# Landing places for raw weight units in the side buffer during the feed-forward weight stream

A Trainium2 kernel in Tile, reviewed for correctness before it was run.

## The reference

~~~python
import math
import jax, jax.numpy as jnp
from jax import lax
import numpy as np
D_MODEL = 1024
BATCH = 1
SEQ = 512
DEPTH = 1
N_MIXERS = 2
N_ATTN_LAYERS = (DEPTH + N_MIXERS - 1) // N_MIXERS
N_SSM_LAYERS = DEPTH // N_MIXERS
ATTN_HEAD_DIM = 64
ATTN_HEADS = D_MODEL // ATTN_HEAD_DIM
Q_BLOCK = 128
SSM_EXPAND = 2
SSM_D_INNER = SSM_EXPAND * D_MODEL
SSM_HEAD_DIM = 64
SSM_HEADS = SSM_D_INNER // SSM_HEAD_DIM
SSM_GROUPS = 8
SSM_STATE = 128
SSM_CONV = 4
SSM_CHUNK = 128
SSM_XBC = SSM_D_INNER + 2 * SSM_GROUPS * SSM_STATE
FFN_DIM = 2816
FFN_CONV = 3
PLE_DIM = 256
LN_EPS = 1e-5
RMS_EPS = 1e-5
DEEPNORM_ALPHA = (2 * DEPTH) ** 0.25
DEEPNORM_BETA = (8 * DEPTH) ** -0.25
kernel_name = "fox_ssd_interleaved_deepnorm_trunk"
def layer_norm(x, g, b):
    xf = x.astype(jnp.float32)
    mu = jnp.mean(xf, axis=-1, keepdims=True)
    var = jnp.mean(jnp.square(xf - mu), axis=-1, keepdims=True)
    return ((xf - mu) * lax.rsqrt(var + LN_EPS) * g + b).astype(x.dtype)
def causal_dwconv(u, w, b):
    K = w.shape[0]
    S = u.shape[1]
    up = jnp.pad(u, ((0, 0), (K - 1, 0), (0, 0)))
    out = b
    for k in range(K):
        out = out + up[:, k:k + S] * w[k]
    return out
def fox_mixer(x, w_in, b_f, w_out):
    Bsz, S, _ = x.shape
    H, Dh = ATTN_HEADS, ATTN_HEAD_DIM
    proj = x @ w_in
    q, k, v, f_logit = jnp.split(proj, [D_MODEL, 2 * D_MODEL, 3 * D_MODEL], axis=-1)
    q = q.reshape(Bsz, S, H, Dh).transpose(0, 2, 1, 3)
    k = k.reshape(Bsz, S, H, Dh).transpose(0, 2, 1, 3)
    v = v.reshape(Bsz, S, H, Dh).transpose(0, 2, 1, 3)
    log_f = jax.nn.log_sigmoid(f_logit.astype(jnp.float32) + b_f)
    c = jnp.cumsum(log_f, axis=1).transpose(0, 2, 1)
    nb = S // Q_BLOCK
    qb = q.reshape(Bsz, H, nb, Q_BLOCK, Dh).transpose(2, 0, 1, 3, 4)
    cqb = c.reshape(Bsz, H, nb, Q_BLOCK).transpose(2, 0, 1, 3)
    kpos = jnp.arange(S)
    scale = 1.0 / math.sqrt(Dh)
    def block(args):
        qi, cqi, bi = args
        s = jnp.einsum('bhqd,bhkd->bhqk', qi, k).astype(jnp.float32) * scale
        s = s + cqi[..., None] - c[:, :, None, :]
        qpos = bi * Q_BLOCK + jnp.arange(Q_BLOCK)
        s = jnp.where(kpos[None, :] <= qpos[:, None], s, -jnp.inf)
        pr = jax.nn.softmax(s, axis=-1)
        return jnp.einsum('bhqk,bhkd->bhqd', pr.astype(v.dtype), v)
    o = lax.map(block, (qb, cqb, jnp.arange(nb)))
    o = o.transpose(1, 0, 3, 2, 4).reshape(Bsz, S, D_MODEL)
    return o @ w_out
def ssd_scan(xh, dt, A, Bm, Cm):
    Bsz, S = xh.shape[0], xh.shape[1]
    G, R, P, N, Q = SSM_GROUPS, SSM_HEADS // SSM_GROUPS, SSM_HEAD_DIM, SSM_STATE, SSM_CHUNK
    nc = S // Q
    def to_chunks(t):
        return jnp.moveaxis(t.reshape((Bsz, nc, Q) + t.shape[2:]), 1, 0)
    xc = to_chunks(xh.reshape(Bsz, S, G, R, P))
    dtc = to_chunks(dt.reshape(Bsz, S, G, R))
    Bc = to_chunks(Bm)
    Cc = to_chunks(Cm)
    A_g = A.reshape(G, R)
    tri = jnp.tril(jnp.ones((Q, Q), dtype=bool))[None, :, :, None, None]
    def step(state, inp):
        x_, dt_, B_, C_ = inp
        acum = jnp.cumsum(dt_ * A_g, axis=1)
        seg = acum[:, :, None] - acum[:, None, :]
        L = jnp.exp(jnp.where(tri, seg, -jnp.inf))
        CB = jnp.einsum('btgn,bsgn->btsg', C_, B_)
        y_intra = jnp.einsum('btsg,btsgr,bsgr,bsgrp->btgrp', CB, L, dt_, x_)
        y_inter = jnp.einsum('btgn,bgrpn,btgr->btgrp', C_, state, jnp.exp(acum))
        w_end = jnp.exp(acum[:, -1:] - acum) * dt_
        new_state = state * jnp.exp(acum[:, -1])[..., None, None] + \
            jnp.einsum('bsgn,bsgr,bsgrp->bgrpn', B_, w_end, x_)
        return new_state, (y_intra + y_inter).astype(jnp.float32)
    state0 = jnp.zeros((Bsz, G, R, P, N), jnp.float32)
    _, y = lax.scan(step, state0, (xc, dtc, Bc, Cc))
    return jnp.moveaxis(y, 0, 1).reshape(Bsz, S, SSM_HEADS, P)
def ssd_mixer(x, w_in, conv_w, conv_b, dt_bias, A_log, D_skip, norm_w, w_out):
    Bsz, S, _ = x.shape
    GN = SSM_GROUPS * SSM_STATE
    proj = x @ w_in
    z, xBC, dt_raw = jnp.split(proj, [SSM_D_INNER, SSM_D_INNER + SSM_XBC], axis=-1)
    xBC = jax.nn.silu(causal_dwconv(xBC, conv_w, conv_b))
    xs, Bm, Cm = jnp.split(xBC, [SSM_D_INNER, SSM_D_INNER + GN], axis=-1)
    dt = jax.nn.softplus(dt_raw.astype(jnp.float32) + dt_bias)
    A = -jnp.exp(A_log.astype(jnp.float32))
    xh = xs.reshape(Bsz, S, SSM_HEADS, SSM_HEAD_DIM)
    y = ssd_scan(xh, dt, A,
                 Bm.reshape(Bsz, S, SSM_GROUPS, SSM_STATE),
                 Cm.reshape(Bsz, S, SSM_GROUPS, SSM_STATE))
    y = y + D_skip[:, None] * xh
    y = y.reshape(Bsz, S, SSM_D_INNER) * jax.nn.silu(z.astype(jnp.float32))
    yg = y.reshape(Bsz, S, SSM_GROUPS, SSM_D_INNER // SSM_GROUPS)
    yg = yg * lax.rsqrt(jnp.mean(jnp.square(yg), axis=-1, keepdims=True) + RMS_EPS)
    y = yg.reshape(Bsz, S, SSM_D_INNER) * norm_w
    return y.astype(x.dtype) @ w_out
def conv_ffn(x, w_up, conv_w, conv_b, w_down):
    u, g = jnp.split(x @ w_up, [FFN_DIM], axis=-1)
    g = causal_dwconv(g, conv_w, conv_b)
    return (jax.nn.gelu(g, approximate=False) * u) @ w_down
def setup_inputs(seed: int = 0) -> dict:
    key = jax.random.key(seed)
    ks = iter(jax.random.split(key, 40))
    def nrm(shape, scale):
        return jax.random.normal(next(ks), shape, jnp.float32) * scale
    D, H = D_MODEL, ATTN_HEADS
    NA, NB = N_ATTN_LAYERS, N_SSM_LAYERS
    beta = DEEPNORM_BETA
    x = nrm((BATCH, SEQ, D), 1.0)
    p = nrm((DEPTH, BATCH, SEQ, PLE_DIM), 1.0)
    attn_w_in = nrm((NA, D, 3 * D + H), D ** -0.5)
    attn_w_in = attn_w_in.at[:, :, 2 * D:3 * D].multiply(beta)
    attn_b_f = jax.random.uniform(next(ks), (NA, H), jnp.float32, 1.0, 6.0)
    attn_w_out = nrm((NA, D, D), beta * D ** -0.5)
    ssm_in_dim = 2 * SSM_D_INNER + 2 * SSM_GROUPS * SSM_STATE + SSM_HEADS
    ssm_w_in = nrm((NB, D, ssm_in_dim), D ** -0.5)
    ssm_conv_w = nrm((NB, SSM_CONV, SSM_XBC), SSM_CONV ** -0.5)
    ssm_conv_b = nrm((NB, SSM_XBC), 0.02)
    dt0 = jnp.exp(jax.random.uniform(next(ks), (NB, SSM_HEADS), jnp.float32,
                                     math.log(1e-3), math.log(1e-1)))
    ssm_dt_bias = dt0 + jnp.log(-jnp.expm1(-dt0))
    ssm_A_log = jnp.log(jax.random.uniform(next(ks), (NB, SSM_HEADS), jnp.float32, 1.0, 16.0))
    ssm_D = 1.0 + nrm((NB, SSM_HEADS), 0.1)
    ssm_norm_w = 1.0 + nrm((NB, SSM_D_INNER), 0.05)
    ssm_w_out = nrm((NB, SSM_D_INNER, D), beta * SSM_D_INNER ** -0.5)
    ln_mix_g = 1.0 + nrm((DEPTH, D), 0.05)
    ln_mix_b = nrm((DEPTH, D), 0.02)
    ffn_w_up = nrm((DEPTH, D, 2 * FFN_DIM), D ** -0.5)
    ffn_conv_w = nrm((DEPTH, FFN_CONV, FFN_DIM), FFN_CONV ** -0.5)
    ffn_conv_b = nrm((DEPTH, FFN_DIM), 0.02)
    ffn_w_down = nrm((DEPTH, FFN_DIM, D), beta * FFN_DIM ** -0.5)
    ln_ffn_g = 1.0 + nrm((DEPTH, D), 0.05)
    ln_ffn_b = nrm((DEPTH, D), 0.02)
    ple_w_proj = nrm((DEPTH, PLE_DIM, D), beta * PLE_DIM ** -0.5)
    ple_w_gate = nrm((DEPTH, D, D), D ** -0.5)
    ple_b_gate = nrm((DEPTH, D), 0.02)
    return {"x": x, "p": p,
            "attn_w_in": attn_w_in, "attn_b_f": attn_b_f, "attn_w_out": attn_w_out,
            "ssm_w_in": ssm_w_in, "ssm_conv_w": ssm_conv_w, "ssm_conv_b": ssm_conv_b,
            "ssm_dt_bias": ssm_dt_bias, "ssm_A_log": ssm_A_log, "ssm_D": ssm_D,
            "ssm_norm_w": ssm_norm_w, "ssm_w_out": ssm_w_out,
            "ln_mix_g": ln_mix_g, "ln_mix_b": ln_mix_b,
            "ffn_w_up": ffn_w_up, "ffn_conv_w": ffn_conv_w, "ffn_conv_b": ffn_conv_b,
            "ffn_w_down": ffn_w_down, "ln_ffn_g": ln_ffn_g, "ln_ffn_b": ln_ffn_b,
            "ple_w_proj": ple_w_proj, "ple_w_gate": ple_w_gate, "ple_b_gate": ple_b_gate}
def reference(x, p, attn_w_in, attn_b_f, attn_w_out, ssm_w_in, ssm_conv_w, ssm_conv_b,
              ssm_dt_bias, ssm_A_log, ssm_D, ssm_norm_w, ssm_w_out, ln_mix_g, ln_mix_b,
              ffn_w_up, ffn_conv_w, ffn_conv_b, ffn_w_down, ln_ffn_g, ln_ffn_b,
              ple_w_proj, ple_w_gate, ple_b_gate):
    for i in range(DEPTH):
        j = i // N_MIXERS
        if i % N_MIXERS == 0:
            mix = fox_mixer(x, attn_w_in[j], attn_b_f[j], attn_w_out[j])
        else:
            mix = ssd_mixer(x, ssm_w_in[j], ssm_conv_w[j], ssm_conv_b[j], ssm_dt_bias[j],
                            ssm_A_log[j], ssm_D[j], ssm_norm_w[j], ssm_w_out[j])
        x = layer_norm(DEEPNORM_ALPHA * x + mix, ln_mix_g[i], ln_mix_b[i])
        ffn = conv_ffn(x, ffn_w_up[i], ffn_conv_w[i], ffn_conv_b[i], ffn_w_down[i])
        x = layer_norm(DEEPNORM_ALPHA * x + ffn, ln_ffn_g[i], ln_ffn_b[i])
        gate = jax.nn.sigmoid(x @ ple_w_gate[i] + ple_b_gate[i])
        x = x + gate * (p[i] @ ple_w_proj[i])
    return x
_drawn_inputs = setup_inputs
def setup_inputs(seed=0):
    import zlib
    import numpy as np
    out = dict(_drawn_inputs(seed))
    spreads = {}
    factors = {'ln_mix_b': 2.848, 'ffn_conv_b': 8.0, 'ln_ffn_b': 3.073, 'ple_b_gate': 24.513}
    for name, (base, spread) in spreads.items():
        noise = np.random.default_rng([zlib.crc32(name.encode()), seed]).standard_normal(out[name].shape)
        drawn = base * np.exp(spread * noise) if base else spread * noise
        out[name] = __import__('jax').numpy.asarray(drawn.astype(out[name].dtype))
    for name, factor in factors.items():
        out[name] = (out[name] * factor).astype(out[name].dtype)
    return out
~~~

## The kernel before

This version gave wrong values:

~~~text
output 0 (1, 512, 1024): relative error 1.085e-01 (under 2e-2 is asked for); farthest at (0, 294, 77): 0.45513564348220825 for -0.8100851774215698
~~~

Parts that the change does not touch are left out, as marked.

~~~python
import itertools
import math
from contextlib import ExitStack
import concourse.bass as bass
import concourse.tile as tile
from concourse import mybir
from concourse._compat import with_exitstack
F32 = mybir.dt.float32
F32R = mybir.dt.float32r
BF16 = mybir.dt.bfloat16
AF = mybir.ActivationFunctionType
ALU = mybir.AluOpType
AX = mybir.AxisListType.X
P = 128
S = 512
D = 1024
H = 16
DH = 64
F = 2816
PLE = 256
NT = S // P
KD = D // P
NF = F // P
PAIRS = (range(0, 3), range(3, 6), range(6, 9))
REST = range(18, 22)
CHUNKS = (None,) + ((1,) * 8 + (0, 1, 2, 1),) * 2 + ((1, 1, 2, 1, 2, 2, 2, 1),)
UP_PAIRS = (1, 2, 3, 4, 5, 6, 7, 8, 9)
KEPT = (1, 3, 4, 5, 6)
IN_DRAM = (7, 8)
BESIDE = {2: (0, 2, 3), 3: (0, 2, 3), 4: (0, 2, 3), 5: (0, 2), 6: (0, 2, 3), 7: (0, 2), 8: (0, 2, 3),
          9: (0, 2, 3), 10: (0, 2)}
DMA_PAIRS = (1, 2)
APART = (1, 2, 3, 4, 5, 6, 7, 8, 9)
HALF = S // 2
ALPHA = 2.0 ** 0.25
EPS = 1e-5
SCALE = 1.0 / math.sqrt(DH)
NEG = -1.0e30
BIG = 3.0e38
UNIT = 1024
WARM = 14
V_HEADS = ((0, 7), (7, 5), (12, 4))
OUT_FIRST = {14: (0, 1), 15: (2, 3), 16: (4,), 17: (5, 6)}
RAW_BUFS = 4
COPIES = (2, 3)
COPIES_LATE = (5, 7, 9, 11)
BANKS = ("six", "six", "two", "six", "six", "six", "two", "six")
SPLIT_BUFS = 5
PT = ((0, 896, 512), (128, 512, 384), (256, 256, 256), (256, 0, 256))
PT_N = 1408
class Weights:
# ... lines 52 to 59 left out
    def load_to(self, i):
        while self.loaded < min(i, len(self.units)):
# ... lines 62 to 64 left out
            else:
                t = self.pool.tile([P, UNIT], F32, tag="raw", name=f"raw{self.loaded}", bufs=RAW_BUFS)
# ... lines 67 to 81 left out
    def cut_to(self, i):
        while self.cut < min(i, len(self.units)):
            self.load_to(self.cut + 1)
            self.make(self.cut)
            self.make(self.cut + 1)
            src, n, inner, make, home, by_dma = self.units[self.cut]
            t = self.raw.pop(self.cut)
            behind = ExitStack()
            if home is not None:
                hi, lo, first = home()
                behind.enter_context(self.tc.issue_after(first))
            else:
                hi, lo = [self.pool.tile([P, UNIT], F32R, tag=g, name=f"{g}{self.cut}", bufs=SPLIT_BUFS)
                          for g in ("whi", "wlo")]
            c = 0
            for piece in [t[:, :n]] if make is None else self.pieces.pop(self.cut):
                e = c + piece.shape[-1]
                self.nc.scalar.activation(hi[:, c:e], piece, AF.Copy)
                if by_dma:
                    self.nc.scalar.activation(lo[:, c:e], piece, AF.Copy, scale=-1.0)
                    self.nc.gpsimd.dma_start(lo[:, c:e].rearrange("p (a b) -> p a b", b=inner), src,
                                             accum_op=ALU.add)
                else:
                    self.nc.vector.tensor_sub(lo[:, c:e], piece, hi[:, c:e].bitcast(F32))
                c = e
            behind.close()
            self.parts[self.cut] = (hi, lo)
            self.cut += 1
    def get(self, i, ahead=1):
        self.cut_to(i + 1 + ahead)
        raw = [u for u in range(self.cut, len(self.units)) if u not in self.more]
        self.load_to(raw[RAW_BUFS - 1] if len(raw) >= RAW_BUFS else len(self.units))
        return self.parts[i]
@with_exitstack
def trunk_layer(ctx: ExitStack, tc: tile.TileContext, xT, x2d, pT, w0, wqk, wv1, wv2, bf, wo, wup, cwb,
                wdn, wpl, wg, bg, gm, bm, gf, bff, out):
    nc = tc.nc
    def three(ps, whi, wlo, xhi, xlo, start, stop, weights_move=False, lo_first=False, on=False):
        pairs = ((wlo, xhi), (whi, xlo), (whi, xhi)) if lo_first else ((whi, xhi), (whi, xlo), (wlo, xhi))
        for n, (w, x) in enumerate(pairs):
            lhsT, rhs = (x, w) if weights_move else (w, x)
            nc.tensor.matmul(ps, lhsT, rhs, start=start and n == 0, stop=stop and n == 2,
                             skip_group_check=on)
    base = ctx.enter_context(tc.tile_pool(name="base", bufs=1))
    psum = ctx.enter_context(tc.tile_pool(name="psum", bufs=6, space=bass.MemoryType.PSUM))
    turns = itertools.cycle(BANKS)
    def bank(name, tag=None):
        tag = tag or next(turns)
        return psum.tile([P, 512], F32, tag=tag, name=name, bufs={"six": 6, "two": 2}[tag])
    def half_rows(w, k0, n, cols):
        return w[k0 * P:(k0 + n) * P, cols * 512:(cols + 1) * 512].rearrange("(k p) c -> p k c", p=P)
    W = Weights(tc, base)
    wv = (None, wv1, wv2)
    u_v, u_qk = {}, [None]
    def add_v(n, pieces):
        k0, w = 0, wv[n].shape[1]
        for c in pieces:
            src = wv[n][k0 * P:(k0 + c) * P, :].rearrange("(k p) c -> p k c", p=P)
            u = W.add(src, n=c * w, inner=w)
            for j in range(c):
                u_v[n, k0 + j] = u, slice(j * w, j * w + w)
            k0 += c
    VF = V_HEADS[0][1] * DH + H
    u_0 = [W.add([(w0[0, :, VF:], 2 * P, nc.scalar)], n=2 * P), W.add(w0[0, :, :VF], n=VF)]
    u_0 += [W.add(w0[k], n=VF + 2 * P) for k in range(1, KD)]
    add_v(1, (2, 3, 3))
    add_v(2, (4, 4))
    for m in range(1, KD):
        u_qk.append([W.add(wqk[m - 1, s], inner=P) for s in range(2)])
    u_o = [[W.add(half_rows(wo, 2 * j, 2, n), inner=512) for j in range(4)] for n in range(2)]
    aside = []
    def side(i):
        return aside[0][:, i, :]
    def t12(b11, i, op=nc.vector.tensor_sub):
        def make(t):
            if t is None:
                to = side(i)
                if len(b11.shape) == 3:
                    to = to.rearrange("p (a b) -> p a b", b=P)
                nc.sync.dma_start(to, b11)
                return None
            t1, t2 = t[:, :512], side(i)
            op(t1, t1, t2)
            op(t2, t[:, 512:], t1)
            return [t1, t2]
        return make
    def t3(t):
        if t is None:
            return None
        nc.vector.tensor_sub(t[:, :512], t[:, 512:], t[:, :512])
        return [t]
    def up_t3(t):
        if t is None:
            return None
        nc.vector.tensor_add(t[:, :512], t[:, 512:], t[:, :512])
        return [t]
    def t4(i, n=2, op=nc.vector.tensor_sub):
        def make(t):
            if t is None:
                return None
            v = t[:, :n * 512]
            op(v, v, aside[0][:, i:i + n, :].rearrange("p a b -> p (a b)"))
            return [v]
        return make
    def down_units(part):
        def b_rows(j, k0, n, cols):
            return half_rows(wdn, 2 * j + k0, n, cols)
        js = PAIRS[part]
        return [(b_rows(j, 0, 2, 0), UNIT, None) for j in js] + \
            [(b_rows(j, 0, 2, 1), UNIT, t12(wdn[2 * j * P:(2 * j + 1) * P, 0:512], i))
             for i, j in enumerate(js)] + \
            [(b_rows(j, 0, 2, 1), UNIT, t3) for j in js] + \
            [([(b_rows(j, 1, 1, 0), 512) for j in js[:2]], UNIT, t4(0)), None,
             (b_rows(js[2], 1, 1, 0), 512, t4(2, 1))]
    def up_units(j):
        f0, f1 = 2 * j, 2 * j + 1
        if j in KEPT + IN_DRAM:
            return (lambda q: W.add(wup[f0, 1 - q], inner=P, by_dma=j in DMA_PAIRS),
                    lambda q: W.add(kept[j, q][:, 0:4:3, :], inner=512),
                    lambda q: W.add([(kept[j, q][:, 2, :], 512), (wup[f1, 1 - q][:, 4:], 512)]),
                    lambda q: W.add([(kept[j, i][:, 1, :], 512) for i in range(2)]))
        def unit(f, q, make=None):
            return W.add(wup[f, 1 - q], inner=P, make=make, by_dma=make is None and j in DMA_PAIRS)
        add = nc.vector.tensor_add
        return (lambda q: unit(f0, q), lambda q: unit(f1, q, t12(wup[f0, 1 - q][:, :4], 3 + q, add)),
                lambda q: unit(f1, q, up_t3),
                lambda q: W.add([(wup[f0, 1 - i][:, 4:], 512) for i in range(2)], make=t4(3, op=add)))
    dram = ctx.enter_context(tc.tile_pool(name="dram", bufs=1, space=bass.MemoryType.DRAM))
    kept = {(j, q): dram.tile([P, 4, 512], F32, name=f"kept{j}_{q}")
            for j in KEPT + IN_DRAM for q in range(2)}
    gq = {f"t{n}": dram.tile([P, 4, 512], F32, name=f"gt{n}") for n in range(1, 5)}
    steps = itertools.cycle(range(16, 32))
    def quad(g, k, n):
        src = gq[g] if g in gq else half_rows(wg, 4 * int(g[1]) - 4, 4, int(g[2]) - 1)
        return src[:, k:k + n, :]
    def gate_copies():
        for to, src in (("t1", "b11"), ("t2", "b22"), ("t4", "b21"), ("t3", "b22")):
            for k in (0, 2):
                seen = yield
                with tc.issue_after(nc.gpsimd.tensor_copy(small[:, 48:49], seen).ins):
                    nc.gpsimd.dma_start(quad(to, k, 2), quad(src, k, 2))
        yield
    def up_copies():
        for j in IN_DRAM:
            for q in range(2):
                for n in range(2):
                    queue = nc.sync if j == IN_DRAM[0] else nc.gpsimd
                    queue.dma_start(kept[j, q][:, 2 * n:2 * n + 2, :].rearrange("p a (k b) -> p (a k) b", b=P),
                                    wup[2 * j + n, 1 - q])
                    yield
    def sums_beside():
        def blocks(j):
            for to, src in ((0, None), (2, None), (3, 0), (1, 3)):
                for q in range(2):
                    t = kept[j, q]
                    if src is None:
                        yield (t[:, to, :].rearrange("p (k b) -> p k b", b=P),
                               wup[2 * j + 1, 1 - q][:, 2 * to:2 * to + 4])
                    else:
                        yield t[:, to, :], t[:, src, :]
        def gates():
            for to, src in (("t1", "b12"), ("t2", "t1"), ("t4", "t2"), ("t3", "b12")):
                for k in range(4):
                    yield quad(to, k, 1), quad(src, k, 1)
        seen = yield
        for to, src in itertools.chain(*[blocks(j) for j in IN_DRAM], gates()):
            m = next(steps)
            nc.scalar.activation(small[:, m:m + 1], zeros[:, :1] if seen is None else seen, AF.Copy)
            with tc.issue_after(nc.gpsimd.tensor_copy(small[:, m + 32:m + 33], small[:, m:m + 1]).ins):
                nc.gpsimd.dma_start(to, src, accum_op=ALU.add)
            seen = yield
    u_up, u_dn = {}, [[] for _ in PAIRS]
    for part in range(4):
        fs = range(6 * part, min(6 * part + 6, NF))
        todo = down_units(part - 1) if part else []
        for i in range(2 * len(fs)):
            f, q = fs[i // 2], i % 2
            j, n = f // 2, i % 4
            if j in UP_PAIRS:
                stages = up_units(j)
                for st, sq in (((0, 0),), ((0, 1),), ((1, 0), (1, 1)), ((2, 0), (2, 1)))[n]:
                    u_up[j, st, sq] = stages[st](sq)
            else:
                u_up[f, q] = W.add(wup[f, 1 - q], inner=P, by_dma=j in DMA_PAIRS)
            for _ in range(CHUNKS[part][i] if part else 0):
                if todo:
                    more = todo.pop(0)
                    if more is None:
                        u_dn[part - 1].append((u_dn[part - 1][-1][0], 512))
                    else:
                        src, c, make = more
                        u_dn[part - 1].append((W.add(src, n=c, inner=512, make=make), 0))
            if j in UP_PAIRS and n == 3:
                u_up[j, 3, 0] = u_up[j, 3, 1] = stages[3](0)
        assert not todo
    def spare(u, n):
        W.more[u] = lambda: aside[0][:, n:n + 2, :].rearrange("p a b -> p (a b)")
    u = u_up[0, 1] + 5
    while u < len(W.units):
        spare(u, 5)
        both = u_up[2, 3, 0] < u + 3 < u_up[9, 1, 0] - 5
        if both:
            spare(u + 3, 3)
        u += 6 if both else 5
    u_r = [[W.add(half_rows(wdn, k, 2, n), inner=512) for k in REST[::2]] for n in range(2)]
    extra, last_cut = [], []
    def apart(i):
        return lambda: [t[:, i] for t in extra] + [last_cut[0]]
    u_p = W.add(pT.rearrange("(k p) t -> p k t", p=P), inner=S, home=apart(0))
    u_pl = [W.add(half_rows(wpl, 0, 2, n), inner=512, home=apart(1 + n)) for n in range(2)]
    u_g = {}
    for g in ("b11", "b21", "t1", "t2", "b22", "t3", "t4"):
        src = gq[g] if g in gq else half_rows(wg, 4 * int(g[1]) - 4, 4, int(g[2]) - 1)
        u_g[g] = [W.add(src[:, 2 * j:2 * j + 2, :]) for j in range(2)]
    tiles = (2, 3, 0, 1)
    tz = tiles[-1]
    tl = slice(tz * P, tz * P + P)
    u_p1 = W.add(pT.rearrange("(k p) t -> p k t", p=P)[:, :, tl], n=2 * P, inner=P)
    u_pl1 = W.add(half_rows(wpl, 0, 2, 0), inner=512)
    zeros = base.tile([P, P], F32, name="zeros")
    nc.vector.memset(zeros, 0.0)
    idle = nc.const_aps.tensor(1.0, [P, 1], BF16)
    warm = bank("warm")
    for _ in range(WARM):
        nc.tensor.matmul(warm[:, :256], idle.to_broadcast([P, P]), idle.to_broadcast([P, 256]),
                         start=True, stop=True)
    ones = base.tile([P, P], F32, name="ones")
    nc.vector.memset(ones, 1.0)
    ident = base.tile([P, P], F32, name="ident")
    nc.gpsimd.affine_select(ident, ones, pattern=[[1, P]], base=0, channel_multiplier=-1,
                            compare_op=ALU.is_equal, fill=0.0)
    small = base.tile([P, 96], F32, name="neghalf")
    neghalf = small[:, :1]
    nc.vector.memset(neghalf, -0.5)
    xh = base.tile([P, KD, S], F32R, tag="xh", name="xh")
    xl = base.tile([P, KD, S], F32R, tag="xl", name="xl")
    edge = ctx.enter_context(tc.tile_pool(name="edge", bufs=1, side="right"))
    edge.tile([P, 120], F32, name="edge")
    oT = ExitStack()
    opool = oT.enter_context(tc.tile_pool(name="opool", bufs=1, side="right"))
    oh = opool.tile([P, KD, S], F32R, name="oh")
    ol = opool.tile([P, KD, S], F32R, name="ol")
    att = ExitStack()
    ap = att.enter_context(tc.tile_pool(name="attn", bufs=2, side="right"))
    V = ap.tile([P, NT, H, 2, DH], F32R, name="V", bufs=1)
    mask = ap.tile([P, S], F32, name="mask", bufs=1)
    nc.gpsimd.memset(mask[:, :S - P], 0.0)
    nc.gpsimd.affine_select(mask[:, S - P:], zeros, pattern=[[-1, P]], base=0, channel_multiplier=1,
                            compare_op=ALU.is_ge, fill=NEG)
    bf_sb = ap.tile([H, 128], F32, name="bf_sb", bufs=1)[:, :1]
    xraw = {}
    def load_x(k):
        xraw[k] = ap.tile([P, S], F32, tag=("KA", "QA")[k % 2], name=f"xraw{k}")
        if k:
            nc.sync.dma_start(xraw[k], xT[k * P:(k + 1) * P, :])
    def cut_x(k, c=slice(0, S)):
        if k == 1 or c.stop == HALF:
            nc.vector.tensor_copy(xh[:, k, c], xraw[k][:, c])
        else:
            nc.scalar.activation(xh[:, k, c], xraw[k][:, c], AF.Copy)
        return nc.vector.tensor_sub(xl[:, k, c], xraw[k][:, c], xh[:, k, c].bitcast(F32)).ins
    load_x(0)
    nc.sync.dma_start(xraw[0][:, :HALF], xT[:P, :HALF])
    W.load_to(2)
    nc.sync.dma_start(xraw[0][:, HALF:], xT[:P, HALF:])
    load_x(1)
    W.load_to(3)
    load_x(2)
    W.load_to(4)
    load_x(3)
    nc.sync.dma_start(bf_sb, bf)
    cut_x(0, slice(0, HALF))
    W.cut_to(2)
    cut_first = cut_x(0, slice(HALF, S))
    logits = {}
    fl_all = ap.tile([P, 128], F32, name="f", bufs=1)
    proj, last_v = {}, []
    def value_rows(n, amid=None):
        h0, nh = V_HEADS[n]
        w = VF if n == 0 else wv[n].shape[1]
        pv = [bank(f"pv{t}_{n}") for t in range(NT)]
        if n == 0:
            for s in range(2):
                proj[0, s] = bank(f"pp0_{s}")
        for k in range(KD):
            if n == 0:
                if k + 4 < KD:
                    load_x(k + 4)
                if 0 < k < KD - 1:
                    cut_x(k + 1)
                hi, lo = W.get(u_0[k + 1])
                c = slice(0, VF)
            else:
                u, c = u_v[n, k]
                hi, lo = W.get(u)
            def some(ts):
                for t in ts:
                    tk = slice(t * P, (t + 1) * P)
                    three(pv[t][:, :w], hi[:, c], lo[:, c], xh[:, k, tk], xl[:, k, tk], k == 0,
                          k == KD - 1, weights_move=True)
            def first_pair(qh, ql, c0, b):
                for s in range(2):
                    a = slice(c0 + s * P, c0 + (s + 1) * P)
                    three(proj[0, s][:, b], qh[:, a], ql[:, a], xh[:, k, b], xl[:, k, b],
                          k == 0 and b.start == 0, k in (0, KD - 1), lo_first=k > 0,
                          on=k > 0 or b.start > 0)
            if n == 0 and k == 0:
                qh, ql = W.parts[u_0[0]]
                for i in range(2):
                    first_pair(qh, ql, 0, slice(i * HALF, (i + 1) * HALF))
                    some((2 * i, 2 * i + 1))
            else:
                some((0,))
                if n == 0:
                    first_pair(hi, lo, VF, slice(0, S))
                some((1, 2, 3))
            if n == 0 and k == 0:
                with tc.issue_after(cut_first):
                    cut_x(1)
            if amid is not None and k == KD // 2:
                amid()
        for t in range(NT):
            if n == 0:
                logits[t] = fl_all[:, t * H:t * H + H]
                nc.scalar.activation(logits[t], pv[t][:, nh * DH:w], AF.Copy)
            v = V[:, t, h0:h0 + nh]
            p3 = pv[t][:, :nh * DH].rearrange("p (h d) -> p h d", d=DH)
            nc.scalar.activation(v[:, :, 0, :], p3, AF.Copy)
            last_v[:] = [nc.vector.tensor_sub(v[:, :, 1, :], p3, v[:, :, 0, :].bitcast(F32)).ins]
    value_rows(0)
    KB = [ap.tile([P, S], F32R, name=f"KB{i}", bufs=1) for i in range(2)]
    QB = [ap.tile([P, S], F32R, name=f"QB{i}", bufs=1) for i in range(2)]
    PTh = [ap.tile([P, PT_N], F32R, name=f"PTh{i}", bufs=1) for i in range(2)]
    PTl = [ap.tile([P, PT_N], F32R, name=f"PTl{i}", bufs=1) for i in range(2)]
    for i in range(2):
        for t in (KB[i], QB[i]):
            nc.gpsimd.memset(t[64:68, :].bitcast(F32), 1.0)
        for t in (PTh[i], PTl[i]):
            nc.gpsimd.memset(t[:, :P].bitcast(F32), 0.0)
    to_keep = [(k, t) for k, t in kept.items() if k[0] in KEPT]
    in_work, made, last_sum, last_mask, last_scale = [], [], [], [], []
    def keep_load(queue=nc.sync):
        if made:
            to, ab = made.pop()
            for n, t in enumerate(ab):
                queue.dma_start(to[:, 2 * n:2 * n + 2, :], t.rearrange("p (a b) -> p a b", b=512))
        if to_keep:
            (j, q), to = to_keep.pop(0)
            ab = (ap.tile([P, UNIT], F32, name=f"ka{j}_{q}", tag="keep", bufs=1),
                  base.tile([P, UNIT], F32, name=f"kb{j}_{q}", tag="raw", bufs=RAW_BUFS))
            for n, t in enumerate(ab):
                nc.sync.dma_start(t.rearrange("p (a b) -> p a b", b=P), wup[2 * j + n, 1 - q])
            in_work.append((to, ab))
    def keep_sums(first=last_mask):
        if in_work:
            behind = ExitStack()
            if first:
                behind.enter_context(tc.issue_after(first[0]))
            to, ab = in_work.pop()
            b11, b21, b12, b22 = [t[:, c:c + 512] for t in ab for c in (0, 512)]
            nc.vector.tensor_add(b11, b12, b11)
            nc.vector.tensor_add(b12, b22, b12)
            nc.vector.tensor_add(b22, b22, b11)
            last_sum[:] = [nc.vector.tensor_add(b21, b21, b22).ins]
            behind.close()
            made.append((to, ab))
    stacks, probs = {}, {}
    def project(m, s):
        hi, lo = W.get(u_qk[m][s])
        ps = bank(f"pp{m}_{s}")
        for k in range(KD):
            c = slice(k * P, (k + 1) * P)
            three(ps, hi[:, c], lo[:, c], xh[:, k, :], xl[:, k, :], k == 0, k == KD - 1,
                  lo_first=True)
        proj[m, s] = ps
    def stack(h):
        m, j = divmod(h, 2)
        a, b = slice(j * 64, j * 64 + 64), slice(64 - j * 64, 128 - j * 64)
        pq, pk = proj[m, 0][a], proj[m, 1][a]
        QA = ap.tile([P, S], F32R, tag="QA", name=f"QA{h}")
        KA = ap.tile([P, S], F32R, tag="KA", name=f"KA{h}")
        qb, kb = QB[h % 2], KB[h % 2]
        nc.sync.dma_start(kb[64:66, :].bitcast(F32), cr[h:h + 1, 2:4, :].bitcast(F32))
        nc.sync.dma_start(qb[66:68, :].bitcast(F32), cr[h:h + 1, 0:2, :].bitcast(F32))
        nc.scalar.activation(QA[a], pq, AF.Copy, scale=SCALE)
        nc.scalar.activation(KA[a], pk, AF.Copy)
        if j:
            nc.sync.dma_start(QA[b].bitcast(F32), QA[a].bitcast(F32))
            nc.sync.dma_start(kb[0:64].bitcast(F32), KA[a].bitcast(F32))
        else:
            nc.scalar.activation(QA[b], pq, AF.Copy, scale=SCALE)
            nc.scalar.activation(kb[0:64], pk, AF.Copy)
        nc.vector.scalar_tensor_tensor(qb[0:64], pq, SCALE, QA[a].bitcast(F32), op0=ALU.mult,
                                       op1=ALU.subtract)
        nc.vector.tensor_sub(KA[b], pk, KA[a].bitcast(F32))
        stacks[h] = (QA, KA, qb, kb)
    def scores(h):
        QA, KA, qb, kb = stacks.pop(h)
        pr = ap.tile([P, 10 * P], F32, tag="pr", name=f"pr{h}")
        nm = ap.tile([P, NT], F32, tag="nm", name=f"nm{h}")
        ls = ap.tile([P, NT], F32, tag="ls", name=f"ls{h}")
# ... lines 483 to 505 left out
        rl = ap.tile([P, NT], F32, tag="rl", name=f"rl{h}")
# ... lines 507 to 528 left out
    def values(h):
# ... lines 530 to 538 left out
        if j2 == 0:
            outs[m] = ap.tile([P, S], F32, tag="o", name=f"o_{m}", bufs=1)
# ... lines 541 to 558 left out
    cr = ap.tile([H, 4, S], F32R, name="cr", bufs=1)
    fa = ap.tile([H, S], F32, tag="KA", name="fa")
    fb = ap.tile([H, S], F32, tag="QA", name="fb")
# ... lines 562 to 570 left out
    fz = ap.tile([H, S], F32, tag="KA", name="fz")
    nc.vector.memset(fz, 0.0)
    fc = ap.tile([H, S], F32, tag="QA", name="fc")
# ... lines 574 to 588 left out
    for h in range(H + 2):
# ... lines 590 to 618 left out
        if h == H:
            y = base.tile([P, NT, D], F32, tag="xh", name="y")
            for t in range(NT):
                nc.sync.dma_start(y[:, t, :], x2d[t * P:(t + 1) * P, :])
    ap.tile([P, 80], F32, name="pad", bufs=1)
    att.close()
    post = ctx.enter_context(tc.tile_pool(name="post", bufs=1))
# ... lines 626 to 628 left out
    cw = post.tile([P, 128], F32, name="cw")[:, :NF * 4].rearrange("p (f c) -> p f c", c=4)
# ... lines 630 to 637 left out
    def half_stats(t, n):
        if n == 0:
            stats[t] = post.tile([P, 2, 6], F32, tag="st", name=f"st{t}", bufs=NT)
        nc.vector.bn_stats(stats[t][:, n, :], y[:, t, n * 512:(n + 1) * 512])
    def norm(t, g, b, meanwhile=None):
        mv = post.tile([P, 4], F32, tag="mv", name="mv", bufs=2)
# ... lines 644 to 664 left out
    x1h = post.tile([P, KD, S], F32R, tag="xh", name="x1h")
    x1l = post.tile([P, KD, S], F32R, tag="xl", name="x1l")
    post.tile([P, 48], F32, name="lead")
    spool = ctx.enter_context(tc.tile_pool(name="spool", bufs=1))
    def cut_tiles(kind, n, bufs, name, dtype=F32R, pool=spool):
        return [pool.tile([P, n, HALF], dtype, tag=f"{kind}{g}", name=f"{name}{g}", bufs=bufs) for g in "hl"]
# ... lines 671 to 676 left out
    rpool = rows.enter_context(tc.tile_pool(name="rows", bufs=1))
    g1, b1 = [row(rpool.tile([P, D], F32, name=n), src) for n, src in (("g1", gm), ("b1", bm))]
# ... lines 679 to 704 left out
    aside.append(base.tile([P, 8, 512], F32, tag="xl", name="side"))
    hpool = ctx.enter_context(tc.tile_pool(name="hpool", bufs=1, side="right"))
    ups = {}
    def up(f, s, c=slice(0, S), amid=None):
        if (f, s) not in ups:
            ups[f, s] = bank(f"{'gu'[s]}{f}", "two" if f >= 6 else None)
        hi, lo = W.get(u_up[f, s], 4 if f > 1 else 2)
        for k in range(KD):
            w = slice(k * P, (k + 1) * P)
# ... lines 714 to 716 left out
    def conv(f):
        pg = ups.pop((f, 0))
        a = gates[f] = hpool.tile([P, S], F32, tag="a", name=f"a{f}", bufs=2)
# ... lines 720 to 744 left out
    def up_step(j, st, s, E, amid=None):
# ... lines 746 to 748 left out
        z, x = ps[:, :HALF], ps[:, HALF:]
        hi, lo = W.get(u_up[j, st, s], 4)
        first, second = slice(0, HALF), slice(HALF, S)
        def go(to, col, on, a=None, sn=None):
# ... lines 753 to 845 left out
    for part in range(4):
        ops = []
        slots = iter(CHUNKS[part] or ())
        def between():
            if next(place) in BESIDE.get(j, ()):
# ... lines 851 to 858 left out
        for f in range(6 * part, min(6 * part + 6, NF)):
# ... lines 860 to 865 left out
            if q == 0 and j not in APART and part < 3:
                E = hpool.tile([P, 8 * HALF], F32, tag="E", name=f"E{j}")
# ... lines 868 to 878 left out
            if j in UP_PAIRS:
                if q == 0:
# ... lines 881 to 885 left out
                    if j in APART:
                        operand_parts(pending.pop(), E)
                        E = hpool.tile([P, 8 * HALF], F32, tag="E", name=f"E{j}")
# ... lines 889 to 902 left out
            else:
# ... lines 904 to 910 left out
                if f == 20:
                    cut_rest(E, 0, 4)
                    E = hpool.tile([P, 8 * HALF], F32, tag="E", name=f"E{j}")
# ... lines 914 to 940 left out
    gb = hpool.tile([P, 2, D], F32, tag="E", name="g2b2")
    g2, b2 = row(gb[:, 0, :], gf), row(gb[:, 1, :], bff)
    x2h = post.tile([P, KD, S], F32R, tag="xh", name="x2h")
    x2l = post.tile([P, KD, S], F32R, tag="xl", name="x2l")
# ... lines 945 to 971 left out
    pl = base.tile([P, NT, D], F32, tag="xl", name="pl")
# ... lines 973 to 1038 left out
    def a_tile(name):
        return hpool.tile([P, S], F32, tag="a", name=name, bufs=2)
# ... lines 1041 to 1113 left out
def kernel(**inputs):
# ... lines 1115 to 1119 left out
    args = [nc.dram_tensor(n, v.shape, mybir.dt.from_np(v.dtype), kind="ExternalInput").ap()
            for n, v in arrays.items()]
    args.append(nc.dram_tensor("out", (S, D), F32, kind="ExternalOutput").ap())
# ... lines 1123 to 1127 left out
~~~

## The change

Weights are streamed as numbered units, each landing in one of four "raw" tiles before it is cut into high and low parts. To fetch further ahead, some units land in unused 512-column rows of the `aside` tile, rows 5–6 at all times and rows 3–4 while the seven-product up projection does not hold sums there. The change opens rows 3–4 again after pair 9 has consumed its sums, so the last up units and the remaining down rows gain prefetch depth without more memory.

~~~diff
--- before.py
+++ after.py
@@ -278,9 +278,9 @@
         W.more[u] = lambda: aside[0][:, n:n + 2, :].rearrange("p a b -> p (a b)")
     u = u_up[0, 1] + 5
     while u < len(W.units):
         spare(u, 5)
-        both = u_up[2, 3, 0] < u + 3 < u_up[9, 1, 0] - 5
+        both = u_up[2, 3, 0] < u + 3 < u_up[9, 1, 0] - 5 or u + 3 > u_up[9, 3, 0] + 5
         if both:
             spare(u + 3, 3)
         u += 6 if both else 5
     u_r = [[W.add(half_rows(wdn, k, 2, n), inner=512) for k in REST[::2]] for n in range(2)]
~~~

## The check

The check is the build for the chip, then a run in the instruction-level simulator with its race detector on. The run must end, and the outputs must be finite and agree with the reference within bounds. The ways it can end:

A. it passes
B. a data race: two accesses to the same memory (SBUF, PSUM or DRAM) that nothing orders, a PSUM bank conflict among them
C. a semaphore race: a wait that different increments can meet, or an increment or clear that is not ordered with a wait and can change what the wait sees
D. deadlock or hang: instructions wait on each other for ever, whether the build finds the cycle, the simulator stops, or the run times out
E. NaN or inf turns up in an output or on the way
F. wrong values: finite, but they differ from the reference by more than the check allows
G. a read of memory that was never written or still holds another tile's data, or an access out of bounds
H. the build refuses the kernel: no space, an operand or instruction that the hardware rules do not allow, or a check of the builder such as low-precision accumulation
I. the chip stops the program with an error

## The review, before the run

The main risk is the lifetime of rows 3–4 of `aside[0]`. `t12(..., 3 + q, add)` leaves its sum t2 there and `t4(3, op=add)` reads it later. Between the two, `spare(u + 3, 3)` must not let a prefetch land on those rows. The framework orders accesses as the code emits them, so an early landing is not a race; the reader simply gets the wrong contents.

**Unit numbers.**
- `u_0` is 0–8, the value units 9–13, `u_qk` 14–27, `u_o` 28–35.
- Part 0 is 36–53, with `u_up[0,1]` = 37, `u_up[1,3,0]` = 46, `u_up[2,1,0/1]` = 49/50 and `u_up[2,3,0]` = 53.
- Part 1 is 54–85 and part 2 is 86–117.
- Part 3 is 118–139, with `u_up[9,1,0]` = 122 and `u_up[9,3,0]` = 129.
- `u_r` is 140–143.

**The spare walk after the change.**
- It starts at u = 42. Units 42 and 47 take rows 5–6 only.
- From 52 to 112 in steps of 6, both places are used; rows 3–4 go to 55, 61, …, 115.
- Units 118, 123 and 128 take rows 5–6 only.
- At u = 133, u + 3 = 136 > 134, so 136 gets rows 3–4. At u = 139, 142 gets them.
- The old tail was 133 and 138.

**New tail.** `get` loads every unit below the fourth uncut unit that is not in `more`.
- 136 is loaded once `cut` = 132 (132, 134, 135, 137). Unit 129, the last reader of t2, is already cut. Safe.
- 139 is loaded at `cut` = 135, after 133 is cut. Safe.
- 142 is loaded at `cut` = 138, after 136 is cut. Safe.
- 142 lies past the units known when the loop ran, but it becomes a plain 1024-column `u_r` unit. `get(138, 4)` already cuts it, well before `pl` takes tag "xl".
- 139 has only 512 columns and fits rows 5–6. The down sums stay in rows 0–2.

**Left edge, unchanged: the least trusted place.** `u_up[2, 3, 0] < u + 3` has no margin, while the other two comparisons each carry 5. At u = 52 it admits unit 55, only two after unit 53.
- Pair 2 is in neither `KEPT` nor `IN_DRAM`, so 49 and 50 leave t2 in rows 3 and 4, and 53 adds them through `t4(3, op=add)`.
- `up_step` calls `W.get(u_up[j, st, s], 4)`. For unit 46 this gives `cut` = 51.
- The uncut units outside `more` are then 51, 53, 54, 56, so `load_to(56)` runs and loads 55 into rows 3–4.
- Unit 53 is made no earlier than the trip with `self.cut` = 52 (`self.make(self.cut + 1)`), which comes in a later `get`.
- So 53 adds raw down-projection weights (D0 of part 0) where t2 should be, for both q.

One weight operand of pair 2's last product is therefore wrong in both gate and up. That spoils a limited set of hidden features with finite numbers. This fits the earlier relative error of 1.085e-01, and nothing in the change moves unit 55 or 53. The omitted middle of `load_to` could only matter if it delayed such loads, and the earlier wrong result speaks against that.

**Other places.**
- Right edge of the old range: 115 is cut before 122 loads its b11 (at `cut` = 120). Safe.
- Rows 5–6: successive users are 5 or 6 apart and prefetch reaches at most `cut` + 4. Safe.
- Kept sums: the SBUF and DRAM-accumulate forms both give b11+b12, b12+b22, b22+t1 and b21+t2, matching the in-place forms.
- Slots: two more units leave the "raw" ring, so pressure falls. Each new landing waits only on units cut earlier, so no cycle appears.
- PSUM, shapes and dtypes are untouched; every added landing place is filled by its DMA before it is read.

Chances: A 3%, B 1%, C 0.5%, D 1%, E 0.5%, F 92%, G 1%, H 0.5%, I 0.5%.

Forecast: F.

## The result

The version gave wrong values.

~~~text
output 0 (1, 512, 1024): relative error 1.085e-01 (under 2e-2 is asked for); farthest at (0, 294, 77): 0.45513564348220825 for -0.8100851774215698
~~~

## The repair

A later version passed the same check. Against the failing version:

~~~diff
--- before.py
+++ after.py
@@ -273,19 +273,19 @@
                         u_dn[part - 1].append((W.add(src, n=c, inner=512, make=make), 0))
             if j in UP_PAIRS and n == 3:
                 u_up[j, 3, 0] = u_up[j, 3, 1] = stages[3](0)
         assert not todo
     def spare(u, n):
         W.more[u] = lambda: aside[0][:, n:n + 2, :].rearrange("p a b -> p (a b)")
     u = u_up[0, 1] + 5
     while u < len(W.units):
         spare(u, 5)
-        both = u_up[2, 3, 0] < u + 3 < u_up[9, 1, 0] - 5 or u + 3 > u_up[9, 3, 0] + 5
+        both = u_up[2, 3, 0] + 6 < u + 3 < u_up[9, 1, 0] - 6 or u + 3 > u_up[9, 3, 0] + 6
         if both:
             spare(u + 3, 3)
         u += 6 if both else 5
     u_r = [[W.add(half_rows(wdn, k, 2, n), inner=512) for k in REST[::2]] for n in range(2)]
     extra, last_cut = [], []
     def apart(i):
         return lambda: [t[:, i] for t in extra] + [last_cut[0]]
     u_p = W.add(pT.rearrange("(k p) t -> p k t", p=P), inner=S, home=apart(0))
     u_pl = [W.add(half_rows(wpl, 0, 2, n), inner=512, home=apart(1 + n)) for n in range(2)]
~~~

## Why

The fault is the left comparison in `spare`'s loop: `both = u_up[2, 3, 0] < u + 3 < u_up[9, 1, 0] - 5 or …`. It gives rows 3–4 of `aside[0]` to a prefetched unit while those rows still hold sums of pair 2. The change leaves that comparison as it was.

**Who owns the rows.** Pair 2 is in neither `KEPT` nor `IN_DRAM`. Its units run `t12(wup[f0, 1 - q][:, :4], 3 + q, add)` and leave t2 in row 3 (unit 49) and row 4 (unit 50). Unit 53, `u_up[2, 3, 0]`, adds those rows through `t4(3, op=add)`.

**Who takes them too early.** The walk reaches u = 52. There 53 < 55 < 117 holds, so `spare(u + 3, 3)` sends unit 55 to rows 3–4. Unit 55 is the first down-projection unit queued in part 1; it holds weights for the down sums of part 0.

**Order of events.**
- `W.get(u_up[j, st, s], 4)` for unit 46 ends `cut_to` with `cut` = 51; units 50 and 51 have been made.
- The uncut units outside `more` are then 51, 53, 54, 56, so `load_to(56)` runs and issues the load of unit 55 over t2.
- `get` for unit 47 brings `cut` to 52 and makes unit 52.
- `get` for unit 48 enters the loop with `cut` = 52, and `self.make(self.cut + 1)` makes unit 53. It adds raw down-projection weights where t2 should be, for gate and up alike.

All accesses are to one tile and are ordered as the code emits them. There is therefore no race and no stale tile to report. The bytes are written and finite, and only the comparison with the reference sees the fault.

The change only moves landings at the tail: 136 and 142 now use rows 3–4. The message is the same before and after, down to the farthest element, which fits a cause outside the tail.

**The repair.** The whole difference to the passing version is one line with three constants.
- `u_up[2, 3, 0] + 6` is the cure. At u = 52, 59 < 55 fails, so the walk steps to 57 and the first unit in rows 3–4 is 60. That unit is loaded only at `cut` = 56 (56, 58, 59, 61), after 53 has been cut. On this walk any addend from 2 to 6 makes the same choice at that edge.
- `u_up[9, 1, 0] - 6` changes nothing: the walk now offers 114 and then 120, which fall on the same sides of 116 and of 117.
- `u_up[9, 3, 0] + 6` alters the tail. With 5, units 135 and 141 would get rows 3–4; with 6, unit 140 does. By the count, 135 would be loaded at `cut` = 131, after 129 is cut, so the tail needed no wider margin.

Changing only the left addend should be enough; this was not run alone. The repair moves every later landing as well, so the runs do not isolate the left edge. The arithmetic does. The body of `load_to` that places a spare unit is left out above. Nothing shown derives the size 1.085e-01 from the bad operand.

## On a chip

A chip would be expected to give the same wrong result with no error, because the prefetch is issued before the add and the dependencies keep that order. This rests on the code; no chip run is shown.

## The review in hindsight

The review was right, in letter and in cause. What decided it was checking a comparison the change leaves alone: the left comparison "has no margin, while the other two comparisons each carry 5". It then replayed `get` for unit 46: `cut` = 51, uncut raw units 51, 53, 54, 56, hence unit 55 loaded before unit 53 is made.

It also cleared the new tail by the same count, and the unchanged error message agrees with that. It used the earlier wrong result as evidence that the omitted lines of `load_to` did not delay the load, which was a fair inference. No real flaw shows.

## What to carry to other kernels

When a prefetched buffer borrows space that holds a temporary, the bound must be set by when the load is issued, not by the unit's place in the list. Work out the largest lead (here units up to `cut` + 4 can be loaded) and require the borrower to lie beyond the temporary's last reader by that lead. Check every edge of the borrowing window, including those a change leaves alone: a version that already gave wrong values and gives the identical message afterwards points to a cause the change did not reach.
